# A change to a kernel

A Trainium2 kernel in Tile. Each change is traced through the code before it is run; then its result is given, and at the end why.

## The inputs

From the reference program:

~~~python
D_MODEL = 1024
BATCH = 1
SEQ = 256
DEPTH = 2
GRID_W = 64
CTX_LEN = 256
N_MIXERS = 2
NORM_EPS = 1e-6
RW_HEAD = 64
RW_HEADS = D_MODEL // RW_HEAD
DECAY_LORA = 64
AAA_LORA = 64
GATE_LORA = 128
LNX_EPS = 64e-5
DA_HEADS = 8
DA_HEAD = D_MODEL // (2 * DA_HEADS)
QBLOCK = 128
ROPE_BASE = 10000.0
ROPE_FREQS = DA_HEAD // 4
N_GROUPS = 4
EXPERTS_PER_GROUP = 8
TOP_K_IN_GROUP = 2
D_EXPERT = D_MODEL // 4
kernel_name = 'hybrid_rwkv7_diffattn_hmoe_prefix_dit'
~~~

The reference program's inputs, by name, type and shape:

~~~text
x: float32 [1, 256, 1024]
c: float32 [1, 1024]
ctx: float32 [1, 256, 1024]
c_ctx: float32 [1024]
norm1_g: float32 [2, 1024]
norm2_g: float32 [2, 1024]
w_mod: float32 [2, 1024, 6144]
b_mod: float32 [2, 6144]
rw_mu: float32 [1, 6, 1024]
rw_w_rkv: float32 [1, 3, 1024, 1024]
rw_w0: float32 [1, 2, 1024]
rw_w1: float32 [1, 2, 1024, 64]
rw_w2: float32 [1, 2, 64, 1024]
rw_a0: float32 [1, 2, 1024]
rw_a1: float32 [1, 2, 1024, 64]
rw_a2: float32 [1, 2, 64, 1024]
rw_g1: float32 [1, 1024, 128]
rw_g2: float32 [1, 128, 1024]
rw_k_k: float32 [1, 1024]
rw_k_a: float32 [1, 1024]
rw_r_k: float32 [1, 16, 64]
rw_lnx_g: float32 [1, 1024]
rw_lnx_b: float32 [1, 1024]
rw_w_o: float32 [1, 1024, 1024]
da_w_qkv: float32 [1, 1024, 3072]
da_q_norm_g: float32 [1, 64]
da_k_norm_g: float32 [1, 64]
da_lam_q1: float32 [1, 64]
da_lam_k1: float32 [1, 64]
da_lam_q2: float32 [1, 64]
da_lam_k2: float32 [1, 64]
da_subln_g: float32 [1, 128]
da_w_o: float32 [1, 1024, 1024]
moe_router_g: float32 [2, 1024, 4]
moe_router_g_b: float32 [2, 4]
moe_router_e: float32 [2, 4, 1024, 8]
moe_router_e_b: float32 [2, 4, 8]
moe_w_gate: float32 [2, 4, 8, 1024, 256]
moe_w_up: float32 [2, 4, 8, 1024, 256]
moe_w_down: float32 [2, 4, 8, 256, 1024]
~~~

## The kernel

This version passes the check below. Parts that the changes do not touch are left out, as marked.

~~~python
import math
from contextlib import ExitStack
import numpy as np
import concourse.bass as bass
import concourse.tile as tile
from concourse import mybir
F32 = mybir.dt.float32
F32R = mybir.dt.float32r
BF16 = mybir.dt.bfloat16
I32 = mybir.dt.int32
AF = mybir.ActivationFunctionType
OP = mybir.AluOpType
AX = mybir.AxisListType
PSUM = bass.MemoryType.PSUM
P = 128
# ... lines 16 to 20 left out
NCH = T // CH
# ... lines 22 to 90 left out
def _rope():
# ... lines 92 to 99 left out
    for r in range(P):
        j = r % 64
        ax, hf, f = j // 32, (j % 32) // 16, j % 16
        C[r] = cos[:, ax, f]
        S[r] = sin[:, ax, f] * (-1 if hf == 0 else 1)
# ... lines 105 to 109 left out
def _consts():
# ... lines 111 to 142 left out
    for which in range(2):
        off = 0
        out = []
        for n, v in c.items():
# ... lines 147 to 151 left out
            out.append(v)
        parts.append(np.concatenate(out, 1))
    return parts
_consts()
AT_POS = dict(
    core=[16, 22, 29, 34, 34, 39],
    next=[4, 5, 11, 15, 18],
# ... lines 159 to 201 left out
d3 v p b4*2 f5*3 b4 c3 v g4 c3 b4 f5 y3*2 c3 g4 f5 v p b4 c3*2 d3*2 f5 v p b4 c3 b4 d3 y3 b4 y3 f5 c3 d3 b4*2 p f5
c3 v d3 f5 g4 y3 g4 y3 d3 c3 g4 b5 f5 d3 c3 d3 g4 c3 g4 b5 f5 d3*2 p f5 c3*2 y3 g4*2 y3*2 t5 c4 d4 t5 f5 n3*2 g5 f5
d4 c4 f5 d4 c4 t5 y4*2 g5 b5 t5 d4 c4 d4 t5 g5 y4*2 c4*2 d4 f5 p b5*2 t5 n3 c4 b5 t5 c4 p t5 f5 c4 t5 d4 y4 n3 c4 d4
t5 p b5 f5 d4 b5 n3 y4 c4 d4 p f5*2 c4 d4 y4 b5 d4 y4 c4 d4 n3 b5 p b5 n3 g5 v g5 p b5*2 n3 g5 d4 c4 b5 d4 b5 c4 t5
b5 d4 v g5 c4 d4 b5 t5 y4*2 c4 v d4 p c4 d4*2 n3 y4 c4 y4 f6 c4 p b5 n3 b5 n3*2 g5 t5 d4 c4 d4 b5 c4 p t5*2 b5 d4 v
c4 b5 d4 y4 g5 y4 c4 p d4 g5 d4 c4 d4 b5 c4 y4*2 c4 g5 d4 c4 b5 c4 d4 p g5 b5 c4 n3*2 g5 d4 b5 f6 b5*2 y4*2 c4 b5 f6
d4 p c4 f6 d4 y4 b5 y4 v d4 f6*2 c4 b5 c4 d4 p f6 b5 c4 f6 d4 c4 b5 d4 v c4 f6*2 d4 y4 b5 y4 c4 f6 d4 p b5*2 f6 b5
c4 p d4 c4 b5 f6 d4 y4 b5 f6 p b5 g5 y4 g5 d4 c4 f6 v g5 d4 p g5 c4 b5 g5 b5 f6 d4 b5 c4 b5*2 d4 f6 v f6 d4 g5 p
g5*2 f6 v d4 g5 d4 c4 g5 f6 b5 f6 y4*2 c4 p g5*2 b5 v f6 p b5 f6 c4 b5 d4 b5 f6*3 c4 d4 y4 b5*2 y4 f6 p c4 f6 c4 v
d4*2 b6 c4*2 f6 c5 y4 f6 y4*2 t6 b6 g6 f6 c5 f6 d5 n4*2 b6 f6 d5 c5 d5 y5 g6 b6*2 p n4 d5 b6 p d5 t6 c5 d5 n4 c5*2
y5 t6 p c5 n4 d5 b6 n4 p g6 y5*2 d5 g6 c5 n4 p b6 v b6 p c5 g6 d5 b6 f6 t6 b6 d5 t6 y5 b6 y5 c5 g6 t6 d5 c5 d5 n4
f6*2 c5 d5 c5 y5 b6 y5 p d5 c5 b6 c5 n4 d5 t6 c5 p b6 d5 b6 n4 c5 b6 d5 y5*2 p t6 n4 c5 d5 b6 n4 d5*2 c5 b6 c5 y5*2
p d5 c5 b6 c5 g6 d5 v g6 c5 p g6 d5 b6 t6 g6 c5 d5 b6 y5 t6 y5 t6 c5 p d5 c5 n4*2 t6 d5 c5 b6 d5 g6 p c5 d5 f7 c5 b6
d5 v c5 b6 p d5 b6 g6 d5 b6 f7 d5 b6 d5 c5 d5 b6 f7 g6 c5 f7 b6 p d5 c5 f7*2 g6 c5 d5 y5 g6 f7 y5 v g6 p d5 f7 c5 g6
v b6 c5 d5 f7*2 c5 p b6 f7 d5 t6 b6 d5 f7 b6 t6*2 p b6 f7 b6 y5 f7 b6*2 y5 b6 y5 f7 b6 y5 d5 c5 b6 y5*2 g6 d5 c5 b6
c5 d5 f7 c5 p g6 c5 b6 v*2 d5 p c5 f7*2 b6 p f7 g6*2 c5 f7 b6 p c5 f7 y5 b6 y5 d5 y5 b6 y5 c5 d5 c5 y5 f7 d5 y5 b6*3
f7*4 b6*2 c5 g6*2 c5 d5 c5*2 d5 f7 b7 d5*2 f7 y5 g6*2 y5*2 t7 c6 g7 n5*2 c6 f7 d6 t7 b7 g7 c6 f7 y6 d6 n5 t7 c6 f7
c6*2 t7 y6*2 f7 t7 d6 t7 c6 n5 c6*2 f7 b7 n5 c6 d6 g7 y6 d6 b7 y6 d6 c6 b7 n5 c6*2 d6 b7 t7 d6 n5 c6 g7 c6 g7 b7 g7
f7 c6 b7 d6 c6 g7 n5 y6 d6 f7*2 y6 c6 d6 c6*3 y6*2 d6*2 g7 t7 c6 n5 t7 c6 d6 n5 c6 g7 d6 c6 d6 n5*2 g7 d6 t7 b7 y6*2
g7 c6 d6 c6 n5*2 d6*2 y6*2 g7*2 c6 d6 b7 c6 d6 b7 t7 c6 g7*2 d6 c6 w c6 t7*2 y6 g7 c6*2 y6 t7*2 g7 d6 c6 g7 b7 d6 c6
b7 d6 y6 d6 y6 g7 c6 d6 g7 d6 c6 d6 g7 y6 c6 y6 d6 g7 c6*2 g7 b7 c6 d6 c6 b7 y6 d6 y6 g7*2 d6 w b7 c6 d6 b7 c6 d6 b7
w c6 d6 b7 c6 d6 b7 w c6 d6 b7 d6 c6 d6 y6 b7 w c6*2 d6 b7 y6*2 b7 d6 w d6 b7 y6 b7 y6 d6 w b7 d6 y6 b7 d6 y6*2 w d6
w b7 d6 b7 w d6*2 b7 y6*2 b7 w n6*2 b7 n6 b7*2 w b7 n6 w b7 n6 b7 n6 b7 w b7 n6 b7*2 w n6 b7*3 w b7*2 n6 w b7 n6
b7*2 w n6 b7*2 w n6 w n6*2 c7 d7 w c7 d7 c7 y7 d7 w y7 d7 w c7 d7*2 c7*2 y7 w d7 c7 d7 c7 y7 w d7 c7 d7 c7 y7 w d7
c7 d7 c7*2 d7 y7 w c7 d7 c7 y7 d7 w c7 d7 c7 d7 y7 w y7*2 c7 w d7 c7*2 d7*2 y7 w c7 d7 c7 d7 y7 w c7 d7 c7 d7 y7 w
c7 d7 c7 d7 c7 d7 y7 w c7 d7 c7 d7 y7 w c7 d7 c7 d7 y7 w y7*2 c7 w d7 c7*2 d7*2 y7 w c7 d7 c7 d7 y7 w c7 d7 c7 d7 y7
w c7 d7 c7 d7 c7 d7 y7 w c7 d7 c7 d7 y7 w c7 d7 c7 d7 y7 w y7*2 c7 w d7 c7 d7 y7 w c7 d7 c7 d7 y7 w c7*2 d7*2 y7*3 w
n7*3 w n7*2 w n7 w n7 w*2 n7 w*2 n7*2 w n7*2 w n7*2 w*2
"""
def scan_order():
    for w in SCAN.split():
        n, _, m = w.partition("*")
        for _ in range(int(m or 1)):
# ... lines 235 to 241 stand in the diff
        two = [([(0, 64), (1, 64)], 0), ([(6, 64), (7, 64)], 256)]
        four = [([(2 + i, 32) for i in range(4)], 128)] + [([(8 + 4 * j + i, 32) for i in range(4)], 384 + 128 * j)
                                                          for j in range(6)]
    else:
        big = [([(2 + i, 96), (30 + i, 32)], 128 + 128 * i) for i in range(2)]
        two = [([(0, 64), (1, 64)], 0)] + [([(4 + 2 * i, 64), (5 + 2 * i, 64)], 384 + 128 * i) for i in range(5)]
        four = [([(14 + 4 * j + i, 32) for i in range(4)], 1024 + 128 * j) for j in range(4)]
    kinds = dict(A=big, P=two, Q=four)
    return [kinds[c].pop(0) for c in ORDER[layer]]
def expert_loads(layer):
    return [(r, c) for es, _ in expert_units(layer) for c in range(3) for r, _ in es]
class Ring:
    def __init__(self):
        self.got, self.todo, self.pools = {}, [], []
    def third(self, dtype=F32):
        self.pools.append(self.pools.pop(0))
        pool, tag, bufs = self.pools[-1]
        return pool.tile([P, 2048], dtype, name="ring", tag=tag, bufs=bufs)
    def more(self, n):
        while n and self.todo:
            if self.todo[0] in (None, "further"):
                return
            f, *a = self.todo.pop(0)
            f(*a)
            n -= 1
class Prog:
    def __init__(self, tc, A, out, dbg=None, stop=None):
        self.tc, self.nc, self.A, self.out = tc, tc.nc, A, out
        self.dbg = dbg or {}
        self.stop = stop
        self.consts2 = None
    def dump(self, name, ap):
        if name in self.dbg:
# ... lines 275 to 379 left out
    def rwkv(self):
        tc, nc, A = self.tc, self.nc, self.A
        with ExitStack() as es:
# ... lines 383 to 400 left out
            xp = self.es.enter_context(tc.tile_pool(name="xp", bufs=1, side="right"))
            self.open_stream(xp)
            segs = ((0, slice(0, NC_)), (1, slice(NC_, T)))
            self.out_proj(self.zs, "wo0", 0, segs, "n2_0", T, self.XP, range(NE, KT))
    def open_stream(self, pool):
        self.xp = pool
# ... lines 407 to 411 left out
    def rwkv_features(self):
# ... lines 413 to 415 left out
        with ExitStack() as es:
            fa = es.enter_context(tc.tile_pool(name="f_a", bufs=1))
            pp = es.enter_context(tc.tile_pool(name="f_ps", bufs=2, space=PSUM))
            xT = fa.tile([P, KT, T], F32, name="xT")
            nc.sync.dma_start(xT, A["xT"])
            ss = pp.tile([P, T], F32, name="ss", tag="ss", bufs=1)
# ... lines 422 to 428 left out
            self.gemv_bank(0, 0, fa, pp, fa, wb=4, tags=(("gv", 1), ("gv", 1)))
# ... lines 430 to 436 left out
            lps = [pp.tile([P, T], F32, name=f"lps{j}", tag="acc", bufs=6) for j in range(6)]
# ... lines 438 to 479 left out
    def rwkv_scan_body(self):
# ... lines 481 to 485 left out
        with ExitStack() as es:
            sb = es.enter_context(tc.tile_pool(name="s_sb", bufs=1))
            ps = es.enter_context(tc.tile_pool(name="s_ps", bufs=1, space=PSUM))
# ... lines 489 to 493 left out
            def pair(o, a, b, start, stop=True):
                for hs in HS:
                    nc.tensor.matmul(o[hs], a[hs], b[hs], start=start, stop=stop, skip_group_check=True)
# ... lines 497 to 522 left out
            def stream(todo):
                parts = [(p, j, k) for p, j in todo for k in range(KT)]
                got = []
                def fetch(n):
                    if n < len(parts):
# ... lines 528 to 532 left out
                        got.append((w, m))
# ... lines 534 to 547 left out
            def feats(p, st, first=False):
# ... lines 549 to 556 left out
                at2 = sb.tile([P, 2, T], F32, name="at", tag="at", bufs=1)
# ... lines 558 to 595 left out
                def norm(i):
# ... lines 597 to 599 left out
                    elif i == 1:
                        nc.scalar.activation(kk, s2[0], AF.Ln, bias=self.epsc[:, 1:2])
                    elif i == 2:
# ... lines 603 to 605 left out
                def bonus(i):
# ... lines 607 to 609 left out
                    elif i == 1:
                        nc.vector.scalar_tensor_tensor(s, s, self.vec("r_k", p), rkv[0], op0=OP.mult, op1=OP.mult)
                    elif i == 2:
# ... lines 613 to 711 left out
            def turns(p, st):
# ... lines 713 to 724 left out
                for z, cg in ((z, cg) for z in range(2) for cg in range(2)):
                    t = ps.tile([P, 4, P], F32, name="tp", tag="g", bufs=3)
# ... lines 727 to 758 left out
            def solve(p, st):
# ... lines 760 to 771 left out
                hf = (slice(0, 16), slice(16, 32))
                def turn(q, v):
                    o = 32 * q + 16 * v
                    nc.vector.transpose(W[:, hf[v]], n[:, o:o + 16, None, :].to_broadcast([P, 16, 2, 16]))
                def first(v):
                    nc.scalar.activation(L[:, hf[v]], W[:, hf[v]], AF.Copy, scale=qm[:, 0:1])
                def second(v):
                    nc.vector.scalar_tensor_tensor(L[:, hf[v]], W[:, hf[v]], qm[:, 1:2], L[:, hf[v]], op0=OP.mult,
# ... lines 780 to 810 left out
                tp = ps.tile([P, 16, 32], F32, name="tl", tag="sv", bufs=1)
                Q = [(slice(64 * h, 64 * h + 32), slice(64 * h + 32, 64 * h + 64)) for h in range(2)]
                for j in range(16):
                    z, c = j // 8, j % 8
                    for h, (q0, q1) in enumerate(Q):
                        nc.tensor.matmul(tp[q1, j, :], NN[q0, z, c, 32:64], Dv[q0, j, :], start=True, stop=True,
# ... lines 817 to 820 left out
                for q0, q1 in Q:
                    nc.scalar.copy(TL[q1], tp[q1])
# ... lines 823 to 829 left out
                xp = ps.tile([P, 2, NCH, 32], F32, name="xp", tag="sv", bufs=1)
                for c in range(NCH):
                    for h, (q0, q1) in enumerate(Q):
                        nc.tensor.matmul(xp[q0, 0, c, :], TL[q1, c, :], DT[q1, c, :], start=True, stop=True,
                                         tile_position=(64 * h + 32, 64 * h))
                        nc.tensor.matmul(xp[q1, 1, c, :], DT[q1, 8 + c, :], TL[q1, 8 + c, :], start=True, stop=True,
# ... lines 836 to 838 left out
                for h, (q0, q1) in enumerate(Q):
                    nc.scalar.copy(LX[q0, 0, :, 32:64], xp[q0, 0])
                    nc.scalar.copy(LX[q1, 1, :, 0:32], xp[q1, 1])
# ... lines 842 to 882 left out
                py = st["py"] = ps.tile([P, T], F32, name="py", tag="py", bufs=1)
# ... lines 884 to 895 left out
            def finish(p, st):
# ... lines 897 to 932 left out
                else:
                    self.zs.append(y)
                yield
            def partial():
# ... lines 937 to 942 left out
                def load(m):
                    w = sb.tile([P, KT, P], F32, name="wo", tag=("f2", "at")[m % 2], bufs=1)
# ... lines 945 to 950 left out
                for m in range(KT):
# ... lines 952 to 954 left out
                    o = ps.tile([P, T], F32, name="po", tag="mm", bufs=1)
# ... lines 956 to 980 left out
            for step in scan_order():
                next(gens[step], None)
# ... lines 983 to 1021 left out
    def out_proj(self, zs, wname, layer, segs, gname, TT, load_res, ks=range(KT)):
        tc, nc, A, X = self.tc, self.nc, self.A, self.X
        m2 = self.modcols(layer, 2)
        with ExitStack() as es:
# ... lines 1026 to 1028 left out
            pp = es.enter_context(tc.tile_pool(name="o_ps", bufs=2, space=PSUM))
            k0, n = ks[0], len(ks)
            ws = []
            for p in range(KT):
                w = wp.tile([P, n, P], F32, name="wo", tag="wo", bufs=KT)
                nc.sync.dma_start(w, A[wname][p, :, k0:k0 + n, :])
                ws.append(w)
# ... lines 1036 to 1039 left out
            ss = pp.tile([P, TT], F32, name="o_ss", bufs=1)
            lt = pp.tile([36, TT], F32, name="lt", bufs=1)
            lp = pp.tile([P, TT // P, 36], F32, name="lp", bufs=1)
# ... lines 1043 to 1050 left out
            for p in range(KT):
                ps = pp.tile([P, TT], F32, name="o_prj", tag="prj", bufs=3)
# ... lines 1053 to 1060 left out
                if p == 1:
                    wf = self.router_front(layer, segs, sp, pp.tile([P, 2, 36], F32, name="bsp", bufs=1), sc,
# ... lines 1063 to 1070 left out
    def attention(self):
# ... lines 1072 to 1075 left out
        ring = self.ring
        segs = ((0, slice(0, NC_)), (1, slice(NC_, T)))
        lat = slice(NC_, T)
        with ExitStack() as es:
# ... lines 1080 to 1082 left out
            with ExitStack() as es2:
                es2.enter_context(tc.manual_schedule(engines=ENGINES))
                pp = es2.enter_context(tc.tile_pool(name="a_ps", bufs=1, space=PSUM))
# ... lines 1086 to 1096 left out
                lp = pp.tile([P, 2], F32, name="lamp", tag="av")
# ... lines 1098 to 1103 left out
                LO = [self.xp.tile([P, 4, T], F32R, name="ALO", tag=f"H{i}") for i in range(2)]
# ... lines 1105 to 1136 left out
                def product(h, which):
                    c, cs = h // 2 * 3 + (0 if which else 2), slice(h % 2 * P, h % 2 * P + P)
                    n0 = 0 if which else NC_
                    ps = pp.tile([P, T - n0], F32, name="a_prj", tag="prj", bufs=2)
                    return ps, lambda k: three(ps, w_of(c, k, cs), (hi(k, slice(n0, T)), lo(k, slice(n0, T))), k)
                def value(g, i, tag, bufs):
                    ps = pp.tile([P, 2 * P], F32, name="v_prj", tag=tag, bufs=bufs)
# ... lines 1144 to 1164 left out
                def turned(h):
                    d = st[h]
                    rw, sqk, sqq = d["rw"], d["sqk"], d["sqq"]
                    s2 = pp.tile([P, T], F32, name="q_ss", tag="ss")
                    nc.tensor.matmul(s2, self.cst("blk"), sqk, start=True, stop=True)
                    qs = pp.tile([P, 2, 2], F32, name="qs", tag="av")
# ... lines 1171 to 1174 left out
                    sw = pp.tile([P, 2, NC_], F32, name="q_sw", tag="sw")
# ... lines 1176 to 1219 left out
                def core(h):
# ... lines 1221 to 1225 left out
                    def scores(qt):
                        s = d["s"] = pp.tile([P, 2, T], F32, name="scp", tag="sc")
# ... lines 1228 to 1245 left out
                    def flip(qt):
                        tp = pp.tile([P, 4, P], F32, name="atp", tag="atp")
                        for kt in range(4):
                            nc.tensor.transpose(tp[:, kt, :], es[qt, 0][:, kt * P:(kt + 1) * P], ident)
                        nc.scalar.copy(AT[:, qt], tp)
# ... lines 1251 to 1265 left out
                    av = pp.tile([P, 2, P], F32, name="av", tag="av")
# ... lines 1267 to 1281 left out
                    zp = pp.tile([P, 2, P], F32, name="zp", tag="av")
# ... lines 1283 to 1289 left out
                def at(*gens):
                    for i in range(40):
                        for g, pos in gens:
                            for _ in range(pos.count(i)):
                                next(g, None)
# ... lines 1295 to 1304 left out
                def out_steps():
                    for hs in (range(5), (5,), (6,), (7,)):
                        for c, h in ((c, h) for c in range(4) for h in hs):
                            if h == 0:
                                ops[c] = pp.tile([P, 2, NC_], F32, name="o_prj", tag=("prj", "prj", "sw", "ss")[c],
# ... lines 1310 to 1318 left out
                ss = pp.tile([P, T], F32, name="a_ss", tag="ss")
                s01 = splits([0, 1, 2])
                for k in range(KT):
# ... lines 1322 to 1325 left out
                    for _ in range(3):
                        next(s01, None)
# ... lines 1328 to 1346 left out
                ZH = self.xp.tile([P, KT, NC_], F32R, name="ZH", tag="X0")
# ... lines 1348 to 1353 left out
                for h in range(7):
                    c = cores[h]
                    gens = [(c, AP["core"])]
                    if h > 0:
                        gens.insert(0, (cores[h - 1], AP["next"]))
                    gens.append((turned(h), AP["turned"]))
                    g = h // 2
                    if h % 2 == 0:
                        gens.append((vals(g, 2), AP["val"]))
                        if h < 6:
                            gens.append((splits([3 * g + 3]), AP["splitk"]))
                            gens.append((splits([3 * g + 4]), AP["splitv"]))
                        else:
                            gens.append((splits([1], "o"), AP["splitv"]))
                    else:
                        gens.append((vals(g + 1, 0), AP["val"]))
                        gens.append((splits([3 * g + 5]), AP["splitk"]))
                        if h == 5:
                            gens.append((splits([0], "o"), AP["splitv"]))
                    gens.append((proj(h + 1), AP["proj"]))
                    at(*gens)
                op = out_steps()
                at((cores[6], AP["next7"]), (turned(7), AP["turned7"]),
# ... lines 1377 to 1383 left out
                ss = pp.tile([P, NC_], F32, name="o_ss", tag="atp")
                rt = pp.tile([P, 2, T], F32, name="rt", tag="sc")
# ... lines 1386 to 1389 left out
                for c in range(4):
                    next(op)
# ... lines 1392 to 1400 left out
                H2 = self.xp.tile([P, KT, NC_], F32, name="H2", tag="H0")
# ... lines 1402 to 1404 left out
    def open_ring(self):
        tc, nc, A = self.tc, self.nc, self.A
        pool = self.es.enter_context(tc.tile_pool(name="ring", bufs=8, side="right"))
# ... lines 1408 to 1418 left out
        ring = self.ring = Ring()
        ring.pools = [(pool, "ring", 8)] * 8
# ... lines 1421 to 1426 left out
        ring.todo = experts(0, STATIC[0]) + ["further"]
        for g in range(4):
            for i, c in enumerate((4 + g, 8 + g, g)):
                ring.todo.append((load, ("q", 3 * g + i), A["wqkv"][c]))
                if 3 * g + i == 3:
                    ring.todo.append(None)
        ring.todo += [(load, ("o", c), A["wo1"][c]) for c in range(4)] + experts(1, STATIC[1]) + ["further"]
        if self.stop == "attn0":
            ring.todo = ring.todo[7:]
        ring.more(8)
    def moe(self, layer, TT):
        tc, nc, A = self.tc, self.nc, self.A
        NT = TT // P
        shapes = expert_units(layer)
        C0, cap = P * len(shapes), 128
        X, h2 = self.X, self.h2
        ident = self.cst("ident")
        ring = self.ring
        third, more = ring.third, ring.more
        wrt, brt = self.wrt[:, layer], self.brt[:, layer]
        with ExitStack() as es:
            mp = es.enter_context(tc.tile_pool(name=f"m{layer}", bufs=1))
            pp = es.enter_context(tc.tile_pool(name=f"m{layer}p", bufs=1, space=PSUM))
            rp_ = es.enter_context(tc.tile_pool(name=f"m{layer}r", bufs=1))
            xp = es.enter_context(tc.tile_pool(name=f"m{layer}x", bufs=1))
            manual = tc.manual_schedule(engines=ENGINES)
            manual.__enter__()
            def st(name, *shape):
                return rp_.tile([P] + list(shape), F32, name=name)
            def bc(t, n):
                return t[:, :, None].to_broadcast([P, NT, n])
            if layer == 0:
                HI, LO = (mp.tile([P, NT, 4, 256], F32R, name=n) for n in ("HI", "LO"))
            else:
# ... lines 1461 to 1472 stand in the diff
                tp = tp.rearrange("p (a c) -> p a c", a=2)
                nc.scalar.copy(HI[:, i, o], tp)
                lows.append(lambda: nc.vector.tensor_tensor(LO[:, i, o], tp, HI[:, i, o].bitcast(F32), OP.subtract))
            def low(n):
                for _ in range(n):
                    lows.pop(0)()
# ... lines 1479 to 1485 stand in the diff
            for n, (i, hf) in enumerate(early[:7]):
                if n in (0, NT):
                    warm(rp[:, 0:4].rearrange("p a b -> p (a b)"), WARM[layer][n > 0])
                rows(i, hf)
            warm(rp[:, 0:4].rearrange("p a b -> p (a b)"), WARM[layer][2])
            lg = self.lg[:, 0:NT]
            def first_max(vals, mx, rc, n, name):
                eq = st(name + "q", NT, n)
                nc.vector.tensor_tensor(eq, vals, bc(mx, n), OP.is_ge)
                nc.vector.tensor_tensor(eq, eq, self.cst(rc)[:, None, :].to_broadcast([P, NT, n]), OP.mult)
                m = st(name + "m", NT)
                nc.vector.tensor_reduce(m, eq, AX.X, OP.max)
                oh = st(name + "o", NT, n)
                nc.vector.tensor_tensor(oh, eq, bc(m, n), OP.is_equal)
                return oh
            gl = lg[:, :, 0:4]
            gm = st("gm", NT)
            nc.vector.tensor_reduce(gm, gl, AX.X, OP.max)
            ohg = first_max(gl, gm, "r4", 4, "c")
            te = st("te", NT, 4, 8)
            nc.vector.tensor_tensor(te, lg[:, :, 4:36].rearrange("p n (g e) -> p n g e", e=8),
                                    ohg[:, :, :, None].to_broadcast([P, NT, 4, 8]), OP.mult)
            el = st("el", NT, 8)
            nc.vector.tensor_reduce(el, te.rearrange("p n g e -> p n e g"), AX.X, OP.add)
            m1 = st("m1", NT)
            nc.vector.tensor_reduce(m1, el, AX.X, OP.max)
            oh1 = first_max(el, m1, "r8", 8, "a")
            el2 = st("el2", NT, 8)
            nc.vector.scalar_tensor_tensor(el2, oh1, -1e30, el, op0=OP.mult, op1=OP.add)
            m2 = st("m2", NT)
            nc.vector.tensor_reduce(m2, el2, AX.X, OP.max)
            oh2 = first_max(el2, m2, "r8", 8, "b")
            Ms = []
            for j, oh in enumerate((oh1, oh2)):
                m = st(f"M{j}", NT, 4, 8)
                nc.vector.tensor_tensor(m, ohg[:, :, :, None].to_broadcast([P, NT, 4, 8]),
                                        oh[:, :, None, :].to_broadcast([P, NT, 4, 8]), OP.mult)
                Ms.append(m.rearrange("p n g e -> p n (g e)"))
            M = rp_.tile([P, NT, 32], F32R, name="M")
            nc.vector.tensor_tensor(M, Ms[0], Ms[1], OP.add)
            rp, cn = rp[:, 0:NT], rp[:, NT]
            for i in range(NT):
                for j in range(i + 1):
                    nc.tensor.matmul(rp[:, i, :], trR[:, int(j < i)], M[:, j, :], start=(j == 0), stop=(j == i))
            for i in range(NT):
                nc.tensor.matmul(cn, trR[:, 1], M[:, i, :], start=(i == 0), stop=(i == NT - 1))
            low(2)
            for i, hf in early[7:]:
                rows(i, hf)
            rk = st("rk", NT, 32)
            nc.vector.scalar_tensor_tensor(rk, rp, 1.0, M.bitcast(F32), op0=OP.add, op1=OP.mult)
            nc.vector.tensor_scalar(rk, rk, 1.0, None, op0=OP.subtract)
            rank = st("rank", NT, 32)
            nc.scalar.copy(rank, rp)
            cnt = st("cntr", 32)
            nc.scalar.copy(cnt, cn)
            def by_count():
                nonlocal rkp, base, erow, ids
                bcs = xp.tile([P, 3, 32], F32, name="bcs", tag="at", bufs=1)
                key, own, perm = (bcs[:, i] for i in range(3))
                nc.vector.scalar_tensor_tensor(key, cnt, 32.0, brt[:, 36:68], op0=OP.mult, op1=OP.add)
                cmp = xp.tile([P, 32, 32], F32, name="cmp", tag="OB", bufs=2)
                nc.vector.tensor_tensor(cmp, key[:, None, :].to_broadcast([P, 32, 32]),
                                        key[:, :, None].to_broadcast([P, 32, 32]), OP.is_gt)
                pos = st("pos", 32)
                nc.vector.tensor_reduce(pos, cmp, AX.X, OP.add)
                nc.vector.tensor_tensor(own[0:32], pos[0:32], ident[0:32, 0:32], OP.mult)
                poc = st("poc", 1)
                nc.vector.tensor_reduce(poc[0:32], own[0:32], AX.X, OP.add)
                nc.vector.tensor_scalar(perm[0:32], self.cst("iota")[0:32, 0:32], poc[0:32], None, op0=OP.is_equal)
                rt = pp.tile([32, TT], F32, name="rt", tag="y", bufs=3)
                for i in range(NT):
                    nc.tensor.transpose(rt[:, i * P:(i + 1) * P], rk[:, i, :], ident)
                rts = xp.tile([32, TT], F32, name="rts", tag="OT", bufs=2)
                nc.scalar.copy(rts, rt)
                yield
                pr = pp.tile([P, NT, 32], F32, name="pr", tag="y", bufs=3)
                ip = pp.tile([1, 32], F32, name="ip", tag="y", bufs=3)
                nc.tensor.matmul(ip, self.cst("pidx")[0:32], perm[0:32], start=True, stop=True)
                ids = rp_.tile([1, 32], I32, name="ids")
                nc.vector.tensor_copy(ids, ip)
                for i in range(NT):
                    nc.tensor.matmul(pr[:, i, :], rts[:, i * P:(i + 1) * P], perm[0:32], start=True, stop=True)
                rkp = st("rkp", NT, 32)
                nc.scalar.copy(rkp, pr)
                i = ring.todo.index("further")
                ring.todo[i:i + 1] = [(load_dyn, r, c) for r, c in expert_loads(layer) if r >= STATIC[layer]]
                more(2)
                yield
                shift = st("shift", 32)
                base = st("base", 32)
                def steps(to, *terms):
                    for (s_, f), prev in zip(terms, [None] + [to] * len(terms)):
                        if prev is None:
                            nc.vector.tensor_scalar(to, s_, f[0], f[1], op0=OP.mult, op1=OP.add)
                        else:
                            nc.vector.scalar_tensor_tensor(to, s_, f, prev, op0=OP.mult, op1=OP.add)
                at_ = (2, 4, 14, 30) if layer == 0 else (2, 6, 8)
                sst = xp.tile([P, 4, 32], F32, name="sst", tag="OT", bufs=2)
# ... lines 1585 to 1588 left out
                if layer == 0:
# ... lines 1590 to 1592 left out
                    steps(base, (s2, (-3.0, -64.0)), (s4, 7.0), (s14, 13.0), (s30, -131.0))
                else:
# ... lines 1595 to 1597 left out
                    steps(base, (s2, (1.0, -64.0)), (s6, -5.0), (s8, 7.0))
                nc.vector.tensor_tensor(slope, slope, pos, OP.mult)
                nc.vector.tensor_tensor(base, base, slope, OP.add)
# ... lines 1601 to 1603 left out
            def onehots(n):
                g, h = divmod(n + 1, 2)
                if h == 0 or n == 0:
                    OHs[g] = xp.tile([P, NT, 256], F32R, name="OH", tag="OH", bufs=2)
                    XGs[g] = xp.tile([P, KT, 256], F32, name="XG", tag="XG", bufs=2)
# ... lines 1609 to 1611 left out
                at = h * P
                for part in parts:
                    (r0, w), nj = part[0], len(part)
                    o = OHs[g][:, :, at:at + nj * w].rearrange("p n (e c) -> p n e c", c=w)
                    at += nj * w
                    for i in range(NT):
                        nc.vector.tensor_tensor(o[:, i], self.cst("iota")[:, None, 0:w].to_broadcast([P, nj, w]),
                                                of[:, i, r0:r0 + nj, None].to_broadcast([P, nj, w]), OP.is_equal)
            def gather(g, k):
                if k % 2 == 0:
                    gps[0] = pp.tile([P, 2, 256], F32, name="gp", tag="ht" if g == 0 and k % 4 else "xg", bufs=1)
                    if g + k == 0:
                        warm(gps[0][:, 0, 0:P], WARM[layer][3])
# ... lines 1625 to 1630 left out
                                         stop=(n == 2 * NT - 1))
                        n += 1
                if k % 2:
                    nc.scalar.copy(XGs[g][:, k - 1:k + 1, c], gp[:, :, c])
            class Unit:
                pass
            def unit(n):
                u = Unit()
                u.n, u.po = n, {}
                es_, u.base = shapes[n]
                u.ne, u.w_ = len(es_), min(w for _, w in es_)
                of = [r for r, w in es_ for _ in range(w // u.w_)]
                u.nj = len(of)
                u.PW = slice(0, P)
                u.w = lambda j, c: ring.got[layer, of[j], c]
                XG, h = XGs[(n + 1) // 2], (n + 1) % 2 * P
                u.xg = lambda k, j: XG[:, k, h + j * u.w_:h + (j + 1) * u.w_]
                return u
            def up(u, k):
                if k == 0:
                    u.pg = pp.tile([P, 512], F32, name="pg", tag="gu", bufs=1)
                for j in range(u.nj):
                    nc.tensor.matmul(u.pg[u.w_ * j:u.w_ * (j + 1), :], u.xg(k, j), u.w(j, k // 4)[:, k % 4 * 512:k % 4 * 512 + 512],
                                     start=(k == 0), stop=(k == 7))
            def act(u):
                PW = u.PW
                u.hs = xp.tile([P, 256], F32, name="hs", tag="hs", bufs=2)
                nc.scalar.activation(u.hs[PW], u.pg[PW, 0:256], AF.Silu)
                nc.vector.tensor_tensor(u.hs[PW], u.hs[PW], u.pg[PW, 256:512], OP.mult)
            def turn(u):
                PW = u.PW
                ht = pp.tile([P, 2, P], F32, name="ht", tag="ht", bufs=1)
                for f in range(2):
                    nc.tensor.transpose(ht[:, f, PW], u.hs[PW, f * P:(f + 1) * P], ident[PW, PW])
# ... lines 1665 to 1673 stand in the diff
                    for j in range(u.nj):
                        js = slice(u.w_ * j, u.w_ * (j + 1))
                        nc.tensor.matmul(u.po[n][js, :], u.HT[:, f, js], u.w(j, 2)[:, f * 1024 + n * 512:f * 1024 + n * 512 + 512], start=(f == 0),
                                         stop=(f == 1))
                PW = u.PW
                nc.scalar.activation(u.OB[PW, 0, n, :], u.po[n][PW, :], AF.Copy, scale=u.gate[PW])
                nc.vector.scalar_tensor_tensor(u.OB[PW, 1, n, :], u.po[n][PW, :], u.gate[PW],
                                               u.OB[PW, 0, n, :].bitcast(F32), op0=OP.mult, op1=OP.subtract)
            def places(u):
                sid = xp.tile([P, 1], F32, name="sid", tag="sid", bufs=2)
                nc.vector.tensor_scalar(sid, self.cst("pidx"), u.base if u.n is None else float(u.base), None, op0=OP.add)
                gs = xp.tile([P, 2], F32, name="gs", tag="gs", bufs=2)
                OT = xp.tile([P, TT], F32R, name="OT", tag="OT", bufs=2)
                for j in range(2):
                    at = xp.tile([P, TT], F32, name="at", tag="at", bufs=1)
                    nc.vector.scalar_tensor_tensor(at, SB[:, j, :], sid, WB[:, j, :], op0=OP.is_equal,
                                                   op1=OP.mult, accum_out=gs[:, j:j + 1])
                u.gate = xp.tile([P, 1], F32, name="gate", tag="gate", bufs=2)
                nc.vector.tensor_tensor(u.gate, gs[:, 0:1], gs[:, 1:2], OP.add)
                nc.vector.tensor_scalar(OT, SB[:, 0, :], sid, None, op0=OP.is_equal)
                nc.vector.scalar_tensor_tensor(OT, SB[:, 1, :], sid, OT.bitcast(F32), op0=OP.is_equal, op1=OP.add)
                u.OT = OT
            m5 = self.modcols(layer, 5)
            segs = ((0, slice(0, NC_)), (1, slice(NC_, 2 * NC_))) if TT == T else ((1, slice(0, NC_)),)
            def join(k, y):
                for s, cs in segs:
                    nc.vector.scalar_tensor_tensor(X[s][:, k, :], y[:, cs], m5[:, k, s:s + 1], X[s][:, k, :],
                                                   op0=OP.mult, op1=OP.add)
            def scatter(k, *us):
                yp = pp.tile([P, TT], F32, name="yp", tag="y", bufs=3)
                for i, (u, h) in enumerate((u, h) for u in us for h in range(2)):
                    PW = u.PW
                    nc.tensor.matmul(yp, u.OB[PW, h].rearrange("p n d -> p (n d)")[:, k * P:(k + 1) * P], u.OT[PW],
                                     start=(i == 0), stop=(i == 2 * len(us) - 1))
                n = us[0].n
                if n is None or n >= len(shapes) - 2:
                    join(k, yp)
                elif n == 0:
# ... lines 1712 to 1716 left out
            def rest_of_router():
                nonlocal SB, WB, erow, nun, cb, sos
                ge = st("ge", NT, 4)
                nc.vector.tensor_tensor(ge, gl, bc(gm, 4), OP.subtract)
                nc.scalar.activation(ge, ge, AF.Exp)
                e2 = st("e2", NT)
                nc.vector.tensor_tensor(e2, m2, m1, OP.subtract)
                nc.scalar.activation(e2, e2, AF.Exp)
                gz = st("gz", NT)
                nc.vector.tensor_reduce(gz, ge, AX.X, OP.add)
                dn = st("dn", NT)
                nc.vector.tensor_scalar(dn, e2, 1.0, None, op0=OP.add)
                nc.vector.tensor_tensor(dn, dn, gz, OP.mult)
                w12 = st("w12", 2, NT)
                nc.vector.reciprocal(w12[:, 0, :], dn)
                nc.vector.tensor_tensor(w12[:, 1, :], w12[:, 0, :], e2, OP.mult)
                yield
                own = base
                sl = st("sl", NT, 32)
                nc.vector.tensor_tensor(sl, rank, own[:, None, :].to_broadcast([P, NT, 32]), OP.add)
                ov = xp.tile([P, NT, 32], F32, name="ov", tag="at", bufs=1)
                nc.vector.tensor_scalar(ov, rank, float(cap), 65536.0, op0=OP.is_ge, op1=OP.mult)
                nc.vector.tensor_tensor(ov, ov, sl, OP.add)
                own_s = []
                for j in range(2):
                    t = st(f"ms{j}", NT, 32)
                    nc.vector.tensor_tensor(t, Ms[j], ov, OP.mult)
                    so = st(f"so{j}", NT)
                    nc.vector.tensor_reduce(so, t, AX.X, OP.add)
                    own_s.append(so)
                yield
                SB = rp_.tile([P, 2, TT], F32, name="SB")
                WB = rp_.tile([P, 2, TT], F32, name="WB")
                for to, j, of in ((SB, 0, own_s[0]), (SB, 1, own_s[1]), (WB, 0, w12[:, 0, :]), (WB, 1, w12[:, 1, :])):
                    spread(to, j, of)
                    yield
                NI = 8 if layer == 0 else 4
                B = xp.tile([P, 32, NI], F32, name="B", tag="hs", bufs=2)
                thr = self.cst("thr")[:, cap // 64 - 1:cap // 64 - 1 + NI]
                nc.vector.tensor_tensor(B, cnt[:, :, None].to_broadcast([P, 32, NI]),
# ... lines 1757 to 1772 stand in the diff
                nc.vector.tensor_scalar(DO[:, :, 0], PI[:, :, 0], 64.0, float(C0 - cap - 64), op0=OP.mult, op1=OP.add)
                nc.vector.tensor_tensor(DO[:, :, 0], DO[:, :, 0], own, OP.subtract)
                yield
                ov = xp.tile([P, NT, 32], F32, name="ov", tag="at", bufs=1)
                for i in range(1, NI + 1):
# ... lines 1778 to 1783 stand in the diff
                    so = st(f"sf{j}", NT)
                    nc.vector.tensor_reduce(so, ov, AX.X, OP.add)
                    sos.append(so)
                yield
                ep = pp.tile([1, P], F32, name="ep", tag="y", bufs=3)
                nc.tensor.matmul(ep, EUc, ident, start=True, stop=True)
                erow = rp_.tile([1, P], I32, name="erow")
                nc.vector.tensor_copy(erow, ep)
                nun = rp_.tile([1, 1], I32, name="nun")
                nc.vector.tensor_copy(nun, PI[0:1, 31, NI - 1:NI])
                cb = st("cb", 1)
                yield
            def spread(to, j, of):
                bp = pp.tile([P, TT], F32, name="bp", tag="y", bufs=3)
                for i in range(NT):
                    nc.tensor.transpose(bp[:, i * P:(i + 1) * P], of[:, i:i + 1].to_broadcast([P, P]), ident)
                nc.scalar.copy(to[:, j, :], bp)
# ... lines 1801 to 1807 stand in the diff
                u.w = lambda j, c: ws[c]
                u.ws = ws
                XG = xp.tile([P, KT, n], F32, name="XGU", tag="XG", bufs=2)
                u.xg = lambda k, j: XG[:, k, :]
                def pick():
                    oh = []
                    for j in range(2):
                        d = xp.tile([P, NT], F32, name="ud", tag="ud", bufs=2)
                        nc.vector.tensor_scalar(d, sos[j], base, None, op0=OP.subtract)
                        o = xp.tile([P, NT, n], F32, name="uo", tag="hs", bufs=2)
                        nc.vector.tensor_tensor(o, self.cst("iota")[:, None, 0:n].to_broadcast([P, NT, n]),
                                                d[:, :, None].to_broadcast([P, NT, n]), OP.is_equal)
                        oh.append(o)
                    uh = xp.tile([P, NT, n], F32R, name="uh", tag="OH", bufs=2)
                    nc.vector.tensor_tensor(uh, oh[0], oh[1], OP.add)
                    for k in range(KT):
                        gp = pp.tile([P, n], F32, name="gpu", tag="xg", bufs=1)
                        m = 0
                        for i in range(NT):
                            for h in (HI, LO):
                                nc.tensor.matmul(gp, h[:, i, k // 2, k % 2 * P:k % 2 * P + P], uh[:, i, :], start=(m == 0),
                                                 stop=(m == 2 * NT - 1))
                                m += 1
                        nc.scalar.copy(XG[:, k, :], gp)
                u.pick = pick
                return u
            regs = {}
            def load_dyn(r, c):
                if r not in regs:
                    regs[r] = nc.sync.value_load(ids[0:1, r:r + 1], min_val=0, max_val=31)
                fetch(regs[r], c, ring.got, (layer, r, c))
            def fetch(reg, c, got, key):
                got[key] = third()
                nc.sync.dma_start(got[key], A["wexp"][layer, bass.ds(reg, 1)].rearrange("o p f -> (o p) f")
                                  [:, c * 2048:(c + 1) * 2048])
            N = len(shapes)
            onehots(0)
            low(len(lows))
            bn = by_count()
            rr = rest_of_router()
            last = None
            for s in range(N):
                cur = unit(s) if s else None
                if s == 0:
                    next(bn, None)
                    for k in range(KT):
                        gather(0, k)
                        if k == (5 if layer == 0 else 6):
                            next(bn, None)
                    cur = unit(0)
                for k in range(KT):
                    up(cur, k)
                    if k % 4 == 3:
                        more(cur.ne)
                    if s == 0 and k == 0:
                        next(bn, None)
                        onehots(1)
# ... lines 1865 to 1872 stand in the diff
                        for n in (s + 2, s + 3):
                            if n < N:
                                onehots(n)
                act(cur)
                if s == 0:
                    for k in range(KT):
                        if k < 4:
                            next(rr)
                        if k == 3:
                            places(cur)
                        gather(1, k)
                        if k == 3:
                            turn(cur)
                else:
                    g, h = divmod(s + 3, 2)
                    side = [lambda k=k: gather(g, k) for k in range(h * 4, h * 4 + 4)] if 2 * g - 1 < N else []
                    for k in range(KT):
                        scatter(k, last)
                        if k in (0, 1, 4, 5) and side:
                            side.pop(0)()
                        if k == 3:
                            turn(cur)
                for n in range(2):
                    down(cur, n)
                more(cur.ne)
                last = cur
            for k in range(KT):
                scatter(k, last)
                if layer == 1:
                    nc.sync.dma_start(self.out[:, k, :], X[1][:, k, :])
            manual.__exit__(None, None, None)
            nc.vector.memset(cb, float(C0))
            ecur = rp_.tile([1, P], I32, name="ecur")
            esh = rp_.tile([1, P], I32, name="esh")
# ... lines 1907 to 1943 left out
~~~

## The check

Each version is built for the chip and then run in the instruction-level simulator with its race detector on. The run must end, and the outputs must be finite and agree with the reference within bounds. A version can fail by a data race, a semaphore race, a deadlock, NaN or inf, wrong values, a read of memory that it has not written, or a refusal by the build. The simulator fills memory that was never written with NaN and refuses most reads of bytes that still belong to an earlier tile. Tile gives a tile its slot at its first write; tiles of one tag take their slots in the order in which the code first writes them, while other ready work may be reordered; a deadlock over slots is found when the kernel is built. The race detector takes semaphore waits and drains, with what follows from them, as order. Queue order serves between TensorE's matmuls and transposes, except in the row-tile case below; on another engine it does not order a compute instruction's write after an earlier compute instruction's read, whatever the distance. It also counts as data races, when nothing orders them, two engines on one PSUM bank and 32-partition quadrant, reads included; two matmuls from different row tiles of one tiling mode into one bank and quadrant; and two Pool instructions in which different Q7 cores both read or both write the same 16 partitions, the cores being counted from each operand's start partition. A wait on an engine's compute instruction covers its earlier compute instructions. Most reads of SBUF or PSUM bytes last written under another tensor's name are refused, padding included.

## Change 1, to the kernel above

~~~diff
--- before.py
+++ after.py
@@ -235,7 +235,7 @@
             yield n
 ORDER = ("PAPQPQPQAPQP", "PQQQQQQQP")
 AHEAD = 1
-WARM = ([4, 4, 0, 8], [4, 6, 0, 0])
+WARM = ([4, 4, 0, 8], [4, 8, 2, 3])
 def expert_units(layer):
     if layer == 1:
         big = []
@@ -1461,12 +1461,7 @@
                 HI, LO = (self.xp.tile([P, NT, 4, 256], F32R, name=n, tag=t) for n, t in (("HI", "X0"), ("LO", "H1")))
             def rows(i, hf):
                 tag = ("gu", "y", "xg", "ht", "po", "po", "y", "gu")[hf * NT + i]
-                if tag != "po":
-                    tp = pp.tile([P, 512], F32, name="htp", tag=tag, bufs=3 if tag == "y" else 1)
-                else:
-                    if not pos_:
-                        pos_.append(pp.tile([P, 2, 512], F32, name="htp", tag="po", bufs=1))
-                    tp = pos_[0][:, (hf * NT + i) % 2, :]
+                tp = pp.tile([P, 512], F32, name="htp", tag=tag, bufs={"y": 3, "po": 2}.get(tag, 1))
                 for k in range(4):
                     nc.tensor.transpose(tp[:, k * P:(k + 1) * P], h2(hf * 4 + k)[:, i * P:(i + 1) * P], ident)
                 o = slice(hf * 2, hf * 2 + 2)
@@ -1479,7 +1474,7 @@
             def warm(ps, n):
                 for _ in range(n):
                     nc.tensor.matmul(ps, self.cst("ones"), self.cst("ones"), start=True, stop=True, skip_group_check=True)
-            lows, pos_ = [], []
+            lows = []
             trR = self.trR
             early = [(i, hf) for hf in range(2) for i in range(NT)]
             rp = pp.tile([P, 5, 32], F32, name="rp", tag="y", bufs=3)
@@ -1665,9 +1660,7 @@
                 u.HT = xp.tile([P, 2, P], F32, name="HT", tag="HT", bufs=1)
                 nc.scalar.copy(u.HT[:, :, PW], ht[:, :, PW])
             def down(u, n):
-                if n == 0:
-                    po = pp.tile([P, 2, 512], F32, name="po", tag="po", bufs=1)
-                    u.po = [po[:, i, :] for i in range(2)]
+                u.po[n] = pp.tile([P, 512], F32, name="po", tag="po", bufs=2)
                 if n == 0:
                     u.OB = xp.tile([P, 2, 2, 512], F32R, name="OB", tag="OB", bufs=2)
                 for f in range(2):
@@ -1757,16 +1750,19 @@
                                         thr[:, None, :].to_broadcast([P, 32, NI]), OP.is_gt)
                 one = xp.tile([P, 32 * NI], F32, name="one", tag="hs", bufs=2)
                 nc.vector.memset(one, 1.0)
+                yield
                 PI = st("PI", 32, NI)
                 nc.vector.tensor_tensor_scan(PI.rearrange("p e i -> p (e i)"), one, B.rearrange("p e i -> p (e i)"), 0.0,
                                              OP.mult, OP.add)
                 nc.vector.tensor_tensor(B, B, self.cst("iota")[:, 0:32][:, :, None].to_broadcast([P, 32, NI]), OP.mult)
+                yield
                 pid1 = st("pid1", 1)
                 nc.vector.tensor_scalar(pid1, self.cst("pidx"), 1.0, None, op0=OP.add)
                 EUc = st("EUc", 1)
                 nc.vector.scalar_tensor_tensor(one, PI.rearrange("p e i -> p (e i)"), pid1,
                                                B.rearrange("p e i -> p (e i)"), op0=OP.is_equal, op1=OP.mult)
                 nc.vector.tensor_reduce(EUc, one, AX.X, OP.add)
+                yield
                 DO = st("DO", 32, NI)
                 nc.vector.tensor_tensor(DO[:, :, 1:], PI[:, :, 1:], PI[:, :, 0:NI - 1], OP.subtract)
                 nc.vector.tensor_scalar(DO[:, :, 1:], DO[:, :, 1:], 64.0, -64.0, op0=OP.mult, op1=OP.add)
@@ -1778,6 +1774,8 @@
                     nc.vector.scalar_tensor_tensor(ov, rank, float(cap + 64 * (i - 1)),
                                                    DO[:, None, :, i - 1].to_broadcast([P, NT, 32]), op0=OP.is_ge, op1=OP.mult)
                     nc.vector.tensor_tensor(sl, sl, ov, OP.add)
+                    if i % 2 == 0:
+                        yield
                 sos = []
                 for j in range(2):
                     nc.vector.tensor_tensor(ov, Ms[j], sl, OP.mult)
@@ -1801,7 +1799,7 @@
             SB = WB = sos = erow = nun = cb = rkp = base = ids = None
             def beyond(base):
                 u = Unit()
-                u.nj, u.n, u.base, u.w_ = 1, None, base, 64
+                u.nj, u.n, u.base, u.w_, u.po = 1, None, base, 64, {}
                 n = 64
                 u.PW = slice(0, n)
                 ws = {}
@@ -1865,8 +1863,8 @@
                         onehots(2)
                     elif s == 0 and k in (2, 3):
                         next(rr)
-                    elif s == 2 and k in (2, 5) or s == 3 and k == 3:
-                        next(rr)
+                    elif s > 1 and k in (3, 6):
+                        next(rr, None)
                     elif s and k == 1:
                         places(cur)
                     if s % 2 and k == 4:
~~~

### Trace

1. The hunks, in order.
 - `WARM`: layer 1 becomes `[4, 8, 2, 3]`, giving more warming matmuls into `rp` (tag `y`) and `gps[0]` (tag `xg`).
 - `rows`: the shared `[P, 2, 512]` tile of tag `po` becomes one `[P, 512]` tile per call, with `bufs` 2.
 - `lows, pos_` becomes `lows`.
 - `down`: `u.po[n]` is its own `[P, 512]` tile, tag `po`, `bufs=2`.
 - `rest_of_router`: three yields are added around `B`, `one` and `PI`, and one yield after each even `i` in the `ov` loop.
 - `beyond`: `u.po` starts as `{}`.
 - The unit loop: `next(rr)` moves to `s > 1 and k in (3, 6)`, with a default of None.

2. PSUM space. Before: `gu` 1, `y` 3, `xg` 1, `ht` 1, and `po` one tile of 4096 bytes, which is 2 banks. That sums to 8. After: `po` is two tiles of 2048 bytes, 2 banks. The sum stays 8, the whole of PSUM per the Trainium skill's PSUM page.

3. Do the `po` tiles of `rows` clash? On layer 0, indices 4 and 5 take the two `po` slots. Each is written by four transposes, read by `nc.scalar.copy(HI...)`, then by the queued `lows` subtraction. The next `po` write is `down(unit 0, 0)`, long after `low(len(lows))`, so both readers stand before it. The VectorE read also needs `HI`, which ScalarE wrote from the same bank, so the two reads are ordered. On layer 1, NT is 2 and indices reach only 3, so `po` is not used there.

4. Is `down` sound? For n=0 and n=1 a fresh bank is written by matmuls with `start=(f == 0)`. ScalarE reads it into `OB[.., 0, n]`, and VectorE then reads the same bank together with that `OB` piece, hence after ScalarE. The following unit's `po[0]` takes the slot of this unit's `po[0]`, whose readers are already written. `unit` already has `u.po = {}`, and `beyond` now gets it too.

5. Warming on layer 1. `warm(rp[:, 0:4]...)` writes 128 columns with start=True before the rank matmuls, each group of which starts with `start=(j == 0)` and finishes before the next. Clearing the bits of the whole bank therefore cuts no open group. The three extra matmuls into `gps[0][:, 0, 0:P]` have the form layer 0 runs with 8. The lines between that and `start` in `gather` are left out; the visible `stop=(n == 2 * NT - 1)` shows a counted group.

6. Count the advances of `rr`. At s=0, `k in (2, 3)` gives calls 1 and 2, and the loop after `act` with `k < 4` gives calls 3 to 6. The yields passed are: after `w12`, after `own_s`, and the four after `spread`. So `SB` and `WB` are complete at call 6, before `places(cur)` at k=3.

7. Does `rr` finish? On layer 0 the remaining yields are three new ones, the one after `DO`, four in the loop (i = 2, 4, 6, 8), one after `sos` and one after `cb`, which makes 10. `ORDER[0]` has 12 letters, so s runs 2 to 11 and gives 20 calls. On layer 1, 8 are needed and 9 letters give 14. `cb` is set before `manual.__exit__`, and later calls return None harmlessly.

8. Which tiles now live across a yield? `B` and `one` are both `tag="hs", bufs=2`. Previously both were born and last read inside one call. Now:
 - call 7 (s=2, k=3) writes `B` and `one`, then yields;
 - call 8 (s=2, k=6) reads `one`, scans into `PI`, multiplies `B`, then yields;
 - call 9 (s=3, k=3) overwrites `one` with the `scalar_tensor_tensor`, reading `B`, and reduces `one` into `EUc`.

9. What happens to tag `hs` between calls 8 and 9? After k=7 of s=2 the loop runs `act(cur)`, whose `u.hs = xp.tile([P, 256], F32, name="hs", tag="hs", bufs=2)` is first written by the ScalarE Silu. The tag's write order is hs of unit 0, hs of unit 1, `B`, `one`, hs of unit 2. Units 0 and 1 have been read by their `turn` and have given up their slots, which `B` and `one` now hold. The Silu of unit 2 needs one of them back, and neither is free until call 9's VectorE instructions have run.

10. Could call 9's VectorE work overtake? The region lies between `manual.__enter__()` and `manual.__exit__`, under `tc.manual_schedule(engines=ENGINES)`. The placing of every step by `k` relies on written order. The definition of `ENGINES` is left out. In written order, VectorE first meets `tensor_tensor(u.hs[PW], u.hs[PW], u.pg...)` of unit 2, which waits for the Silu. The Silu waits for the release of `B` or `one`, and that release stands behind the same VectorE instruction. The cycle closes: Silu, release, call 9, VectorE multiply, Silu.

11. Does layer 1 escape? Its calls 7, 8 and 9 fall at the same s and k, since `ORDER[1]` has 9 letters, so it has the same cycle. Layer 0 already suffices.

12. The `ov` tile, tag `at`, `bufs=1`. Call 10 (s=3, k=6) ends at the yield after `DO`. Call 11 (s=4, k=3) writes `ov` for i=1, 2 and yields; call 12 (s=4, k=6) does i=3, 4 and yields. Next, at s=5, k=1, `places(cur)` writes `at = xp.tile(... tag="at", bufs=1)` on VectorE. The single slot still belongs to `ov`, which calls 13, 14 and the `sos` step use afterwards on VectorE. In written order this is a second cycle, on one engine alone.

13. Other operands are unchanged in kind: the same scan, the same `tensor_scalar`, no GpSimd operand in PSUM, and `PI`, `EUc`, `DO`, `sl` sit in the `st` pool under their own names, so holding them over a yield costs nothing.

14. Forecast. The PSUM regrouping and the count of advances hold. The new yields leave both `hs` slots occupied while `act` of unit 2 asks for a third, and later leave the only `at` slot occupied while `places` asks for it. Neither depends on timing once the written order is kept, and a slot cycle is found when the kernel is built, ahead of any values. The one reservation is the unseen `ENGINES` list.

Verdict before the run: it deadlocks (chance of passing: 4 in 100).

### Result

The version deadlocked.

~~~text
DeadlockException: Deadlock detected!
Tile hs_8228 (needed by I-8229, InstActivation from kernel.py::1653) is waiting for a slot of tag 'hs' (without tag= or offset=, a tile's tag is its name) of pool 'm0x' (bufs=2); all of that tag's slots are held by B_8209, one_8211.
Tile yp_8261 (needed by I-8262, InstMatmult from kernel.py::1699) is waiting for a slot of tag 'y' of pool 'm0p' (bufs=3); all of that tag's slots are held by yp_8231, yp_8244, yp_8257.
Tile ring_8319 (needed by I-8320, InstDMACopy from kernel.py::1839) is waiting for a slot of tag 'ring' (without tag= or offset=, a tile's tag is its name) of pool 'ring' (bufs=8); all of that tag's slots are held by ring_8041, ring_8043, ring_8153, ring_8164, ring_8196, ring_8207, ring_8224, ring_8226.
If the tiles on a line above must be live at the same time, raise bufs= for their tag or give some of them another tag.
  line 1937, in kernel: with tile.TileContext(nc) as tc:
~~~

## Trying a fix

Step 9 found it: hs_8228, needed by I-8229, lacks a slot of 'hs' (bufs=2), held by B_8209 and one_8211; yp and ring waits follow. Both must be finished within s == 2. Step 12's hidden `at` cycle needs a fresh `ov` per use.

~~~diff
--- before.py
+++ after.py
@@ -1770,6 +1770,6 @@
                 nc.vector.tensor_tensor(DO[:, :, 0], DO[:, :, 0], own, OP.subtract)
                 yield
-                ov = xp.tile([P, NT, 32], F32, name="ov", tag="at", bufs=1)
                 for i in range(1, NI + 1):
+                    ov = xp.tile([P, NT, 32], F32, name="ov", tag="at", bufs=1)
                     nc.vector.scalar_tensor_tensor(ov, rank, float(cap + 64 * (i - 1)),
                                                    DO[:, None, :, i - 1].to_broadcast([P, NT, 32]), op0=OP.is_ge, op1=OP.mult)
@@ -1779,4 +1779,5 @@
                 sos = []
                 for j in range(2):
+                    ov = xp.tile([P, NT, 32], F32, name="ov", tag="at", bufs=1)
                     nc.vector.tensor_tensor(ov, Ms[j], sl, OP.mult)
                     so = st(f"sf{j}", NT)
@@ -1864,5 +1865,5 @@
                     elif s == 0 and k in (2, 3):
                         next(rr)
-                    elif s > 1 and k in (3, 6):
+                    elif s > 1 and k in (3, 6) or s == 2 and k == 4:
                         next(rr, None)
                     elif s and k == 1:
~~~

Calls 7, 8 and 9 now fall at k = 3, 4 and 6 of s == 2, so `B` and `one` are last read before that unit's `act`. Each `ov` is written and read between two yields, leaving `at` free for `places`. No tag or `bufs` grows, and all yields stay. Layer 0 has 21 later calls for 10 yields, layer 1 has 15 for 8. What remains is a fault hidden by the deadlock, perhaps in the left-out lines of `scatter`. Chance of passing: 88 in 100.

The patched version passed the check.

The run confirms that the patched version builds and passes, but it was not run on a chip. The patch cures the fault for the check and keeps every `yield`; it packs three advances of `rr` into s == 2. "Both must be finished within s == 2" is stricter than the rule: the Silu of unit 2 needs one free slot of `hs`, so one of the two tiles finished in time would do. A larger `bufs` for `hs`, or tiles of their own in `st`, are other places to mend, space permitting. The same holds for `ov` in tag `at`: a fresh tile per use is one cure, not the only one. The `ov` hunks were not tested alone.

## Why change 1 failed

A tile keeps its slot until its last use, and tiles of one tag are first written in written order. The check's description gives the order of the first writes, and the message shows both slots of `hs` still held by `B` and `one`. Before the change no `yield` lay between the birth and the last read of `B` and `one`, nor inside the `ov` work up to `sos`. That protected tags `hs` and `at`, although other code used them too.

On a chip. The build stops while the instructions are being ordered, so no program exists and nothing reaches a chip.

The trace in hindsight. The forecast before the first run was right. Steps 8 to 10 decided it. Recounted, `rr` needs 16 calls on layer 0, 6 at s=0 and 10 later against 20 offered; layer 1 needs 8 later against 14. The patched version offers 21 and 15. Step 10 had a reservation over the left-out `ENGINES`; the deadlock agrees with its reading. Step 5 leaned on left-out lines of `gather`. Step 12's cycle over `at` is not in the message. It follows from the code but was not run on its own, and the patched version avoids it by giving each use of `ov` its own tile in that tag. Layer 1's own cycle in step 11 was likewise not run alone.

To carry over. When a `yield` is added inside a generator whose steps are interleaved with other code, list each pooled tile alive across it, and count the tiles of the same tag that the other code first writes before the generator's last read.
